# A change to a kernel

A Trainium2 kernel in raw Bass. Each change is traced through the code before it is run; then its result is given, and at the end why.

## The inputs

From the reference program:

~~~python
D_MODEL = 1024
BATCH = 1
SEQ = 256
DEPTH = 2
N_MIXERS = 4
ROPE_THETA = 500000.0
NORM_EPS = 1e-6
QBLK = 128
NEG_INF = -1e30
POS_BIG = 1e30
D_FF = ((-(-8 * D_MODEL // 3) + 255) // 256) * 256
NSA_HEAD_DIM = 64
NSA_HEADS = D_MODEL // NSA_HEAD_DIM
NSA_KV_HEADS = 4
CMP_LEN = 32
CMP_STRIDE = 16
CMP_HIDDEN = 4 * NSA_HEAD_DIM
SEL_LEN = 64
SEL_TOP = 16
NSA_WIN = 512
MLA_HEADS = 16
MLA_NOPE = 64
MLA_ROPE = 32
MLA_V = 64
MLA_Q_LORA = 768
MLA_KV_LORA = 256
SWA_HEADS = 16
SWA_KV_HEADS = 2
SWA_HEAD_DIM = 64
SWA_WIN = 128
DIFF_HEAD_DIM = 64
DIFF_HEADS = D_MODEL // (2 * DIFF_HEAD_DIM)
kernel_name = "hybrid_nsa_mla_swa_diff_interleaved"
~~~

The reference program's inputs, by name, type and shape:

~~~text
x: float32 [1, 256, 1024]
positions: int32 [1, 256]
ln_mix_pre: float32 [2, 1024]
ln_mix_post: float32 [2, 1024]
ln_ffn_pre: float32 [2, 1024]
ln_ffn_post: float32 [2, 1024]
ffn_w_gate: float32 [2, 1024, 2816]
ffn_w_up: float32 [2, 1024, 2816]
ffn_w_down: float32 [2, 2816, 1024]
nsa_w_in: float32 [1, 1024, 2608]
nsa_cmp_pe_k: float32 [1, 32, 64]
nsa_cmp_w1_k: float32 [1, 2048, 256]
nsa_cmp_w2_k: float32 [1, 256, 64]
nsa_cmp_pe_v: float32 [1, 32, 64]
nsa_cmp_w1_v: float32 [1, 2048, 256]
nsa_cmp_w2_v: float32 [1, 256, 64]
nsa_w_out: float32 [1, 1024, 1024]
mla_w_in: float32 [1, 1024, 1056]
mla_q_norm: float32 [1, 768]
mla_kv_norm: float32 [1, 256]
mla_w_q_up: float32 [1, 768, 1536]
mla_w_kv_up: float32 [1, 256, 2048]
mla_w_out: float32 [1, 1024, 1024]
swa_w_in: float32 [0, 1024, 1280]
swa_sinks: float32 [0, 16]
swa_w_out: float32 [0, 1024, 1024]
diff_w_in: float32 [0, 1024, 3072]
diff_lam_q1: float32 [0, 64]
diff_lam_k1: float32 [0, 64]
diff_lam_q2: float32 [0, 64]
diff_lam_k2: float32 [0, 64]
diff_subln: float32 [0, 128]
diff_w_out: float32 [0, 1024, 1024]
~~~

## The kernel

This version passes the check below. Parts that the changes do not touch are left out, as marked.

~~~python
import math
from contextlib import ExitStack
import concourse.bass as bass
from concourse import mybir
from concourse.alu_op_type import AluOpType as ALU
F32 = mybir.dt.float32
F32R = mybir.dt.float32r
I32 = mybir.dt.int32
ACT = mybir.ActivationFunctionType
AX = mybir.AxisListType
P = 128
SEQ, D, F = 256, 1024, 2816
T = SEQ // P
# ... lines 14 to 16 left out
HD = 64
HEADS = 16
QUAD = 4
TURNS = HEADS // QUAD
UNITS = T * QUAD
KVW = 256
CMP_STRIDE, CMP_LEN = 16, 32
NCMP = SEQ // CMP_STRIDE - 1
CROWS = QUAD * NCMP
CK = CMP_LEN * HD // P
GATES = 3 * HEADS
NOPE, ROPE = 64, 32
# ... lines 29 to 33 left out
SLOT = 2048
# ... lines 35 to 38 left out
def two_pi_parts():
    parts, rest = [], TWO_PI
    for _ in range(3):
        unit = 2.0 ** (math.floor(math.log2(rest)) - 7)
        part = math.floor(rest / unit) * unit
# ... lines 44 to 52 left out
NSA_OUT = NSA_Q1 + 3 * (TURNS - 1)
# ... lines 54 to 60 left out
class Tally:
    def __init__(self, eng, sem):
        self.eng, self.sem, self.n = eng, sem, 0
    def link(self, ins):
        ins.then_inc(self.sem, 1)
        self.n += 1
        self.eng.wait_ge(self.sem, self.n)
def trunk(nc, x, positions, inv_freq, gains, lat_gain, nsa_w_in, pe_k, pe_v, w1_k, w1_v, w2_k, w2_v, nsa_w_out,
          mla_w_in, w_q_up, w_kv_up, mla_w_out, w_gate_up, w_down, out):
    with ExitStack() as ctx:
# ... lines 71 to 73 left out
        def sem(name):
            if name not in sems:
                sems[name] = ctx.enter_context(nc.semaphore(name))
            return sems[name]
# ... lines 78 to 120 left out
        blockmask = sb("blockmask", [P, QUAD])
# ... lines 122 to 142 left out
        w2 = w2_.rearrange("p (v c n) -> p v c n", v=2, c=2)
        vbd = vbd_.rearrange("p (g n) -> p g n", g=TURNS)
# ... lines 145 to 147 left out
        hidcT_rep = hidcT_[:, 2 * CROWS:].rearrange("p (c g i n) -> p c g i n", c=2, g=TURNS, i=QUAD)
# ... lines 149 to 165 left out
        bank = [ctx.enter_context(nc.psum_tensor(f"bank{i}", [P, 512], F32)) for i in range(8)]
        def rows(w, c0, n, cols):
            return w[c0 * P:(c0 + n) * P, cols].rearrange("(c p) n -> p c n", p=P)
# ... lines 169 to 172 left out
        def home(n):
            for first in (FFN0, MLA_IN, FFN1):
                if first <= n < first + 2:
                    return more_hi[n - first], more_lo[n - first]
            if n in (NSA_OUT, MLA_OUT + 3):
                return part_hi, part_lo
            s = (n - 1) % 3 if NSA_OUT < n < NSA_OUT + 4 else n % 3
            return w_hi[s], w_lo[s]
# ... lines 181 to 192 left out
        def split_hi(act, n, width, turn=None, part=None):
            s, (hi, _), cols = n % 3, home(n), piece(width, part)
            if part != 1:
                act.wait_ge(loaded[s], 16 * (n // 3 + 1) if turn is None else turn * 16 + 16 * (n // 3 + 1))
                if turn is not None:
                    act.wait_ge(weights_used, at(n, turn, -2))
                elif n in (FFN0, FFN0 + 1):
                    act.wait_ge(sem("nsa_out"), T * TURNS + 1)
                elif n in (FFN1, FFN1 + 1):
                    act.wait_ge(sem("mla_out"), T * TURNS + 1)
                elif n >= 3:
                    act.wait_ge(weights_used, used_before(n))
            ins = act.activation(hi[:, cols], raw[s][:, cols], ACT.Copy)
            if part != 0:
                ins.then_inc(hi_ready, 1)
        def split_lo(dve, n, width, turn=None, part=None):
            s, (hi, lo), cols = n % 3, home(n), piece(width, part)
            if part != 1:
                dve.wait_ge(hi_ready, at(n, turn, 1))
            ins = dve.tensor_tensor(lo[:, cols], raw[s][:, cols], hi[:, cols].bitcast(F32), ALU.subtract)
            if part != 0:
                ins.then_inc(lo_ready, 1)
        def take(pe, n, turn=None):
            pe.wait_ge(lo_ready, at(n, turn, 1))
# ... lines 217 to 220 left out
        def project(pe, n, dst, chunks, width, first=0, total=KC, base=0, ts=range(T), done=True):
            hi, lo = home(n)
            for c in range(chunks):
                for t in ts:
                    tok = slice(t * P, (t + 1) * P)
# ... lines 226 to 232 left out
        def project_down(pe, n, stat_hi, stat_lo, t, chunks=range(2), stop=False):
            hi, lo = home(n)
            for c in chunks:
                for half in range(2):
                    at_ = c * D + half * 512
# ... lines 238 to 241 left out
        def wait_used(eng, n, turn=None):
# ... lines 243 to 265 left out
        def post_root(tally, s, t, n):
# ... lines 267 to 271 left out
            for half in range(2):
# ... lines 273 to 277 left out
                ins = act.activation(squares, acc(s, t, half)[:], ACT.Square, accum_out=stat(s, t, 4 + half))
                if t == 0 and half == 0:
                    ins.then_inc(sem("half_squared"), 1)
# ... lines 281 to 289 left out
        def gained(dve, s, t, n):
# ... lines 291 to 296 left out
            for half in ((1, 0) if t == 0 else (0, 1)):
# ... lines 298 to 300 left out
                dve.tensor_tensor(u[:, t, cols], acc(s, t, half)[:], gain[:, g, cols],
                                  ALU.mult).then_inc(sem(f"gained{s}"), 1)
        inverted, inverses = [0], {}
        def invert(tally, root_, total, width, rest=EPS, done=None):
# ... lines 305 to 312 left out
            ins = dve.tensor_tensor(root_, root_, b, ALU.mult)
            if done is None:
                tally.link(ins)
            else:
                ins.then_inc(done, 1)
# ... lines 318 to 322 left out
        def post_norm(tally, s, t, go_on=True):
            dve = tally.eng
            dve.wait_ge(sem(f"gained{s}"), 2 * t + 2)
            for half in range(2):
                cols = slice(half * 512, (half + 1) * 512)
                dve.scalar_tensor_tensor(h[:, t, cols], u[:, t, cols], stat(s, t, 7), h[:, t, cols],
                                         ALU.mult, ALU.add).then_inc(sem(f"h_ready{s}"), 1)
# ... lines 330 to 332 left out
        def pre_norm(dve, s, t, half):
            wait_gain(dve, 2 * s)
            cols = slice(half * 512, (half + 1) * 512)
            dve.tensor_tensor(u[:, t, cols], h[:, t, cols], gain[:, 2 * s % 4, cols],
                              ALU.mult).then_inc(sem(f"u_ready{s}"), 1)
# ... lines 338 to 416 left out
        def piece_lo(dve, s, j):
            dst, src = piece_views(j, act_lo)
            hi, _ = piece_views(j, act_hi)
            dve.wait_ge(sem(f"o{s}_hi"), j + 1)
            dve.tensor_tensor(dst, src, hi.bitcast(F32), ALU.subtract).then_inc(sem(f"o{s}_lo"), 1)
# ... lines 422 to 425 left out
        def rope(tally, view, half, c, s, shape, last_sem=None):
# ... lines 427 to 439 left out
            tally.link(dve.tensor_tensor(tmp(0), x1, c, ALU.mult))
            tally.link(dve.tensor_tensor(tmp(1), x2, s, ALU.mult))
            tally.link(dve.tensor_tensor(tmp(2), x2, c, ALU.mult))
            tally.link(dve.tensor_tensor(tmp(3), x1, s, ALU.mult))
            tally.link(dve.tensor_tensor(x1, tmp(0), tmp(1), ALU.subtract))
            ins = dve.tensor_tensor(x2, tmp(2), tmp(3), ALU.add)
            if last_sem is None:
                tally.link(ins)
            else:
                ins.then_inc(last_sem, 1)
        def heads_table(tab, heads, step):
            a = tab[:, 0:T, 0:16:step]
            return a.unsqueeze(2).to_broadcast([P, T, heads, 16 // step])
        block = ctx.enter_context(nc.Block())
        @block.sync
        def _(sp):
            def load(n, src, turn=None):
                s = n % 3
                if n >= 3:
                    sp.wait_ge(lo_ready, at(n, turn, -2))
                chunks, width = src.shape[1], src.shape[2]
                dst = raw[s][:, 0:chunks * width].rearrange("p (c n) -> p c n", c=chunks)
                sp.dma_start(dst, src).then_inc(loaded[s], 16)
            def load_ffn(base, layer):
                def gate_up(n, j, half, turn=None):
                    load(n, rows(w_gate_up[layer], 4 * half, 4, bass.ds(j * 2 * FB, 2 * FB)), turn)
                def down(n, j, turn=None):
                    load(n, w_down[layer][bass.ds(j * FB, FB), :].rearrange("(c p) n -> p c n", p=P), turn)
# ... lines 468 to 474 left out
            def block_cols(lo, n):
                return slice(lo, lo + n)
            sp.dma_start(h[:, 0, :], x[0:P, :]).then_inc(sem("x_loaded0"), 16)
            sp.dma_start(gain[:, 0, :], gains[0:1, :].to_broadcast([P, D])).then_inc(sem("first_gain_loaded"), 16)
            for b in range(3):
                for half in range(2):
                    load(NSA_KV + 2 * b + half, rows(nsa_w_in, 4 * half, 4, block_cols(D + 512 * b, 512)))
                    if b == 0 and half == 0:
                        sp.dma_start(h[:, 1, :], x[P:2 * P, :]).then_inc(sem("x_loaded1"), 16)
            load(NSA_GATES, rows(nsa_w_in, 0, KC, block_cols(D + 6 * KVW, GATES)))
            for first, w in ((NSA_W1K, w1_k), (NSA_W1V, w1_v)):
                for half in range(2):
                    load(first + half, rows(w, 8 * half, 8, block_cols(0, 256)))
            def load_q(n, cols, turn=None):
                for k in range(3):
                    load(n + k, rows(nsa_w_in, 3 * k, (3, 3, 2)[k], cols), turn)
            load_q(NSA_Q0, block_cols(0, KVW))
            with sp.Fori(0, TURNS - 1) as turn:
                load_q(NSA_Q1, bass.ds((turn + 1) * KVW, KVW), turn)
            for m in range(4):
                load(NSA_OUT + m, rows(nsa_w_out, 4 * (m // 2), 4, block_cols(512 * (m % 2), 512)))
            load_ffn(FFN0, 0)
            for b in range(2):
                for half in range(2):
                    load(MLA_IN + 2 * b + half, rows(mla_w_in, 4 * half, 4, block_cols(512 * b, 512)))
            load(MLA_IN + 4, rows(mla_w_in, 0, KC, block_cols(D, ROPE)))
            def load_up(n, q_cols, kv_cols, turn=None):
                for k in range(2):
                    load(n + k, rows(w_q_up, 3 * k, 3, q_cols), turn)
                load(n + 2, rows(w_kv_up, 0, KVC, kv_cols), turn)
            load_up(MLA_UP0, block_cols(0, QUAD * DK), block_cols(0, QUAD * 2 * HD))
            with sp.Fori(0, TURNS - 1) as turn:
                load_up(MLA_UP1, bass.ds((turn + 1) * (QUAD * DK), QUAD * DK),
                        bass.ds((turn + 1) * (QUAD * 2 * HD), QUAD * 2 * HD), turn)
            for m in range(4):
                load(MLA_OUT + m, rows(mla_w_out, 4 * (m // 2), 4, block_cols(512 * (m % 2), 512)))
            load_ffn(FFN1, 1)
            for t in range(T):
                for half in range(2):
                    sp.wait_ge(sem("h_ready3"), 2 * t + half + 1)
                    cols = slice(half * 512, (half + 1) * 512)
# ... lines 516 to 518 left out
        def _(pool):
            pool.memset(eps[:], EPS).then_inc(sem("eps"), 1)
            pool.dma_start(pos_i[:], positions).then_inc(sem("pos_loaded"), 16)
            pool.dma_start(invf[:], inv_freq.to_broadcast([P, 16])).then_inc(sem("pos_loaded"), 16)
# ... lines 523 to 526 left out
            def load_gain(i, layer):
                pool.dma_start(gain[:, i, :], gains[4 * layer + i:4 * layer + i + 1, :].to_broadcast([P, D])) \
# ... lines 529 to 531 left out
            for v, w in enumerate((w2_k, w2_v)):
                pool.dma_start(w2[:, v, :, :], w.rearrange("(c p) n -> p c n", p=P)).then_inc(sem("w2_loaded"), 16)
# ... lines 534 to 536 left out
            pool.memset(blockmask[:], 1.0).then_inc(sem("masks0"), 1)
            pool.wait_ge(sem("masks0"), 4)
            pool.affine_select(out=mask[:, P:SEQ], in_=mask[:, P:SEQ], compare_op=ALU.is_ge, fill=NEG, base=0,
                               pattern=[[-1, P]], channel_multiplier=1).then_inc(sem("masks"), 1)
            for t in range(T):
                base = t * P - (CMP_LEN - 1)
                pool.affine_select(out=cmask[:, t, :], in_=cmask[:, t, :], compare_op=ALU.is_ge, fill=NEG, base=base,
                                   pattern=[[-CMP_STRIDE, NCMP]], channel_multiplier=1).then_inc(sem("masks"), 1)
                pool.affine_select(out=anyvalid[:, t:t + 1], in_=anyvalid[:, t:t + 1], compare_op=ALU.is_ge,
                                   fill=0.0, base=base, pattern=[[0, 1]],
                                   channel_multiplier=1).then_inc(sem("masks"), 1)
            pool.affine_select(out=blockmask[:], in_=blockmask[:], compare_op=ALU.is_ge, fill=0.0, base=0,
                               pattern=[[-NCMP, QUAD]], channel_multiplier=1).then_inc(sem("blockmask0"), 1)
            pool.wait_ge(sem("blockmask0"), 1)
            pool.affine_select(out=blockmask[:], in_=blockmask[:], compare_op=ALU.is_ge, fill=0.0, base=NCMP - 1,
                               pattern=[[NCMP, QUAD]], channel_multiplier=-1).then_inc(sem("masks"), 1)
            for a in (qT[:], kT, kcT, cT, vbd):
                pool.memset(a, 0.0).then_inc(sem("padded"), 1)
            pool.wait_ge(sem("padded"), 5)
            pool.memset(c2T[0][HD:P, :, SEQ - 1:SEQ], 0.0).then_inc(sem("padded"), 1)
            pool.wait_ge(sem("padded"), 6)
# ... lines 558 to 560 left out
            for i, used in enumerate(("u_ready0", "h_ready0", "u_ready1", "h_ready1")):
                pool.wait_ge(sem(used), 2 * T)
                load_gain(i, 1)
                if i == 1:
                    pool.dma_start(lat_g[:], lat_gain.to_broadcast([P, D])).then_inc(sem("lat_gain_loaded"), 16)
        @block.tensor
        def _(pe):
# ... lines 568 to 577 left out
            def ffn(base, s, turned):
# ... lines 579 to 614 left out
                take(pe, n + 2)
# ... lines 616 to 621 left out
            def first_block(s, n, turned=0):
                for b in range(turned, 2):
                    turn_half(s, 0, b)
                for t in range(T):
                    for k in range(KC):
                        if k % 4 == 0:
                            pe.wait_ge(sem(f"u{s}_lo"), 2 * t + k // 4 + 1)
                            if t == 0:
                                take(pe, n + k // 4)
# ... lines 631 to 634 left out
                        (hi, lo), c, tok = home(n + k // 4), k % 4, slice(t * P, (t + 1) * P)
                        last = product(pe, bank[t][:], act_hi[:, k, tok], act_lo[:, k, tok],
                                       hi[:, c * 512:(c + 1) * 512], lo[:, c * 512:(c + 1) * 512],
# ... lines 638 to 644 left out
            def scores(m, unit):
                nsa = m == "nsa"
                branches, rows_ = (2, P) if nsa else (1, DK)
                turn, n = divmod(unit, UNITS)
                t, i = divmod(n, QUAD)
                if i == 0:
                    pe.wait_ge(sem(f"{m}_qT"), turn * T * 2 + 2 * (t + 1))
                    if not nsa:
                        pe.wait_ge(sem("mla_kT"), turn * T * 2 + 2 * (t + 1))
                keys = (t + 1) * P
                q = queries[m][turn % 2][0:rows_, i, t * P:(t + 1) * P]
                dst = bank[n % 2][:, 0:branches * keys]
                if nsa:
                    k = kT[0:rows_, turn, :].rearrange("p (b s) -> p b s", b=2)[:, :, 0:keys]
                    dst = dst.rearrange("p (b s) -> p b s", b=2)
                else:
                    k = mkT[0:rows_, turn % 2, i, 0:keys]
                pe.matmul(dst, q, k, start=True, stop=True).then_inc(sem(f"{m}_scores"), 1)
            def values(m, unit):
                nsa = m == "nsa"
# ... lines 665 to 670 stand in the diff
                    for kt in range(t + 1):
                        p = pT[:, n % 2, (b * (t + 1) + kt) * P:(b * (t + 1) + kt + 1) * P]
                        if nsa:
                            v = vsw[:, kt, b, turn * HD:(turn + 1) * HD]
                        else:
                            v = mv[:, kt, turn * KVW + i * HD:turn * KVW + (i + 1) * HD]
                        last = pe.matmul(bank[4 if t == 0 else 7][:, b * KVW + i * HD:b * KVW + (i + 1) * HD],
                                         p, v, start=kt == 0, stop=kt == t)
                last.then_inc(sem(f"{m}_values"), 1)
            def cmp_scores(turn):
                if turn > 0:
                    pe.wait_ge(sem("cmp_taken"), turn * T)
                for t in range(T):
                    for i in range(QUAD):
                        at_ = t * 64 + i * NCMP
                        last = pe.matmul(bank[5][:, at_:at_ + NCMP], queries["nsa"][turn % 2][:, i, t * P:(t + 1) * P],
                                         kcT[:, turn * NCMP:(turn + 1) * NCMP], start=True, stop=True)
                last.then_inc(sem("cmp_scores"), 1)
            def cmp_turn(turn):
                pe.wait_ge(sem("cmp_exp"), turn + 1)
                for t in range(T):
                    last = pe.transpose(bank[5][0:CROWS, (1 + t) * P:(2 + t) * P], cs[:, t, 0:CROWS], ident[:])
                last.then_inc(sem("cmp_turned"), 1)
            def cmp_values(turn):
                pe.wait_ge(sem("cmp_probsT"), turn + 1)
                for t in range(T):
                    last = pe.matmul(bank[5][:, t * KVW:(t + 1) * KVW], cT[:, t * P:(t + 1) * P], vbd[:, turn, :], start=True,
                                     stop=True)
                last.then_inc(sem("cmp_values"), 1)
            def attend(m, turn, fill):
                nsa = m == "nsa"
                branches = 2 if nsa else 1
                def turn_probs(n):
                    t, i = divmod(n, QUAD)
                    if turn < TURNS - 1 and 2 <= n < (6 if nsa else UNITS):
                        pe.wait_ge(sem(f"{m}_qT"), (turn + 1) * T * 2 + min(n - 1, 4))
                        if n > 5:
                            pe.wait_ge(sem("mla_kT"), (turn + 1) * T * 2 + n - 5)
                    if turn < TURNS - 1:
                        turn_next(m, turn + 1, n)
                    pe.wait_ge(sem(f"{m}_exp"), turn * UNITS + n + 1)
                    for b in range(branches * (t + 1)):
                        last = pe.transpose(bank[2 + n % 2][:, b * P:(b + 1) * P],
                                            places[m][(turn * UNITS + n) % 3][:, b * P:(b + 1) * P], ident[:])
                    last.then_inc(sem(f"{m}_turned"), 1)
                for n in range(UNITS):
                    unit = turn * UNITS + n
                    pe.wait_ge(sem(f"{m}_masked"), unit + 1)
                    if unit + 2 < TURNS * UNITS:
                        scores(m, unit + 2)
                    fill(n, 0)
                    turn_probs(n)
                    fill(n, 1)
                    if unit > 0:
                        values(m, unit - 1)
                    if nsa:
                        if n == 3:
                            cmp_scores(turn)
                        if n == 5:
                            cmp_turn(turn)
                        if n == 6:
                            cmp_values(turn)
                    fill(n, 2)
# ... lines 734 to 764 left out
            def kv_block(b):
                for half in range(2):
                    take(pe, NSA_KV + 2 * b + half)
# ... lines 768 to 771 left out
            for v in range(2):
                for t in range(T):
                    for g in range(4):
                        src = kvc[:, t, (v * 4 + g) * 2 * HD:(v * 4 + g + 1) * 2 * HD]
# ... lines 776 to 782 left out
            def compress(v, n, dst):
                for half in range(2):
                    take(pe, n + half)
                    hi, lo = home(n + half)
                    for c in range(8):
                        k = 8 * half + c
                        last = product(pe, dst, blk_hi[:, k, :], blk_lo[:, k, :], hi[:, c * 256:(c + 1) * 256],
                                       lo[:, c * 256:(c + 1) * 256], k == 0, k == CK - 1)
                    last.then_inc(weights_used, 1)
            compress(0, NSA_W1K, bank[1][0:CROWS, 0:256])
            pe.wait_ge(sem("ks_roped"), 1)
            pe.wait_ge(sem("c2T_v"), 1)
            for b in range(2):
                for t in range(T):
                    for g in range(QUAD):
                        lo = b * KVW + g * HD
                        last = pe.transpose(bank[(3, 4, 5, 0)[2 * b + t]][0:HD, g * P:(g + 1) * P],
                                            kstage[:, t, lo:lo + HD], ident[:])
# ... lines 801 to 803 left out
            compress(1, NSA_W1V, bank[7][0:CROWS, 0:256])
            def turn_hidc(v):
                pe.wait_ge(sem("gelu_done"), v + 1)
                for c in range(2):
                    last = pe.transpose(bank[2 + v][:, c * 64:c * 64 + CROWS], hidc[0:CROWS, v, c * P:(c + 1) * P],
                                        ident[0:CROWS, 0:CROWS])
# ... lines 810 to 812 left out
            project_rows(NSA_Q0, [bank[6][:, t * KVW:(t + 1) * KVW] for t in range(T)], [3, 3, 2], KVW)
            pe.wait_ge(sem("kT_out"), 1)
            turn_hidc(1)
            pe.wait_ge(sem("hidcT_out"), 1)
            pe.wait_ge(sem("w2_loaded"), 32)
            pe.wait_ge(sem("kT_out"), 4)
# ... lines 819 to 831 stand in the diff
                    tile, c = divmod(k, 3)
                    if t == 0 and c == 0:
                        take(pe, first + tile)
                    (hi, lo), tok, cols = home(first + tile), slice(t * P, (t + 1) * P), slice(c * KVW, (c + 1) * KVW)
                    last = product(pe, bank[6][:, t * KVW:(t + 1) * KVW], act_hi[:, k, tok], act_lo[:, k, tok],
                                   hi[:, cols], lo[:, cols], k == 0, k == KC - 1)
                    if j == 2 * KC - 1:
                        last.then_inc(weights_used, 3)
            pe.wait_ge(sem("nsa_roped"), 1)
            for part in range(4):
                turn_queries("nsa", 0, part, bank[2 + part // 2][:, part % 2 * 256:part % 2 * 256 + 256])
            pe.wait_ge(sem("nsa_q_out"), T)
# ... lines 844 to 855 stand in the diff
                        first = (0, 3, 6, 8, 12, 16)[n - 1]
                        some = (2, 2, 1, 2, 2)[n - 1]
                        last = (3, 6, 8, 12, 16)[n - 1]
                        q_part(NSA_Q1 + 3 * turn + 3, range(first, first + some) if at_ == 0 else range(first + some, last))
                return fill
            def out_product(n, s, t, k, half):
                (hi, lo), tok = home(n + half + 2 * (k // 4)), slice(t * P, (t + 1) * P)
                cols = slice(k % 4 * 512, (k % 4 + 1) * 512)
                return product(pe, acc(s, t, half)[:], act_hi[:, k, tok], act_lo[:, k, tok], hi[:, cols],
                               lo[:, cols], k == 0, k == KC - 1)
            def wait_lo(pe, s, j):
                pe.wait_ge(sem(f"o{s}_lo"), j + 1)
            def early_output(n, m, s, turn):
                first = {"nsa": ((3, 0, 0), (4, 0, 1), (5, 0, 2), (6, 0, 3)),
                         "mla": ((3, 0, 0), (3, 0, 1), (4, 0, 2), (4, 0, 3), (5, 1, 0), (5, 1, 1), (6, 1, 2), (6, 1, 3))}[m]
                then = {"nsa": ((2, 0, 4), (3, 0, 5), (6, 1, 0), (7, 1, 1), (7, 1, 2), (7, 1, 3)),
                        "mla": ((2, 0, 4), (3, 0, 5), (4, 1, 4), (5, 1, 5))}[m]
                def fill(step, at_):
                    if turn == TURNS - 2 and step == (0 if m == "nsa" else 1) and at_ == 1:
# ... lines 875 to 877 left out
                    if turn == TURNS - 1 and step == 0 and at_ == 0:
                        pe.wait_ge(sem(f"{m}_out"), T * (TURNS - 2) + 2)
                        turn_piece(pe, s, 1)
                    if turn == TURNS - 1 and step == 1 and at_ == 1:
                        wait_lo(pe, s, 1)
                    if turn == TURNS - 1 and step == 7 and at_ == 2:
                        pe.wait_ge(sem(f"{m}_out"), T * (TURNS - 1) + 2)
                        turn_piece(pe, s, 2)
                        turn_piece(pe, s, 3)
                    if at_ == 2:
                        for step_, half, k in first if turn == TURNS - 2 else then:
                            if step_ == step:
                                if k % 4 == 0:
                                    take(pe, n + half + 2 * (k // 4))
                                if k == 0:
                                    wait_lo(pe, s, 0)
                                if k == 4:
                                    wait_lo(pe, s, 1)
                                out_product(n, s, 0, k, half)
                return fill
            def output(n, m, s):
                values(m, TURNS * UNITS - 1)
                take(pe, n + 3)
# ... lines 901 to 916 left out
                turn_half(s + 1, 0, 0)
                wait_lo(pe, s, 4)
                for half in range(2):
                    for k in range(4, KC):
                        last = out_product(n, s, 1, k, half)
# ... lines 922 to 929 stand in the diff
                attend("nsa", turn, early_output(NSA_OUT, "nsa", 0, turn))
            output(NSA_OUT, "nsa", 0)
            ffn(FFN0, 1, 2)
            first_block(2, MLA_IN)
            def turn_latents(t, b):
# ... lines 935 to 942 left out
            take(pe, MLA_IN + 2)
# ... lines 944 to 946 left out
            take(pe, MLA_IN + 3)
            project(pe, MLA_IN + 3, [bank[2][:], bank[3][:]], 4, 512, 4)
            take(pe, MLA_IN + 4)
# ... lines 950 to 954 left out
            def up_part(n, width, c, first, total, base, done, dst=(5, 6)):
                for t in range(T):
                    (hi, lo), k, tok, cols = home(n), first + c, slice(t * P, (t + 1) * P), slice(c * width, (c + 1) * width)
                    last = product(pe, bank[dst[t]][:, 0:width], lat_hi[:, base + k, tok], lat_lo[:, base + k, tok],
                                   hi[:, cols], lo[:, cols], k == 0, k == total - 1)
                if done:
                    last.then_inc(weights_used, 1)
            def up_q(first, k):
                tile, c = divmod(k, 3)
                if c == 0:
                    take(pe, first + tile)
                up_part(first + tile, QUAD * DK, c, 3 * tile, QC, 0, c == 2)
            def up_kv(first, c, dst=(5, 6)):
                if c == 0:
                    take(pe, first + 2)
# ... lines 970 to 1014 left out
        def _(act):
# ... lines 1016 to 1058 left out
            def attend(m, turn, first=None, splits=None):
# ... lines 1060 to 1062 left out
                def exps(unit):
# ... lines 1064 to 1066 left out
                    act.wait_ge(sem(f"{m}_masked"), unit + 1)
                    for b in range(branches):
                        v = places[m][unit % 3][:, b * keys:(b + 1) * keys]
                        ins = act.activation(v, v, ACT.Exp, bias=nmax[:, unit % 3, b:b + 1], scale=scale,
                                             accum_out=rsum[:, t, i, b + 1:b + 2])
                    ins.then_inc(sem(f"{m}_exp"), 1)
# ... lines 1073 to 1075 left out
                def probs(n):
                    t = n // QUAD
                    width = branches * (t + 1) * P
                    act.wait_ge(sem(f"{m}_turned"), turn * UNITS + n + 1)
                    copy(pT[:, n % 2, 0:width], bank[2 + n % 2][:, 0:width]).then_inc(sem(f"{m}_probsT"), 1)
                def cmp_probs():
                    act.wait_ge(sem("cmp_turned"), turn + 1)
                    copy(cT[0:CROWS, :], bank[5][0:CROWS, P:3 * P]).then_inc(sem("cmp_probsT"), 1)
# ... lines 1084 to 1171 left out
            for t in range(T):
                act.wait_ge(sem("c_turned"), t + 1)
                src = bank[6 + t][:].rearrange("p (g s) -> p g s", g=4)
                copy(c2T[0][0:HD, :, t * P:(t + 1) * P], src[0:HD]).then_inc(sem("c2T_k_half"), 1)
# ... lines 1176 to 1193 left out
            act.wait_ge(sem("padded"), 6)
            for k in range(2):
                act.wait_ge(sem("k_turned"), k + 1)
                copy(kT[0:HD, :, k * P:(k + 1) * P], bank[(3, 4)[k]][0:HD, :].rearrange("p (g s) -> p g s", g=QUAD)) \
                    .then_inc(sem("kT_out"), 1)
            act.activation(hidc[0:CROWS, 0, :], bank[1][0:CROWS, 0:256], ACT.Gelu_apprx_tanh) \
# ... lines 1200 to 1203 left out
            copy(hidcT, bank[2][:, 0:128].rearrange("p (c n) -> p c n", c=2)[:, :, 0:CROWS]) \
                .then_inc(sem("hidcT_out"), 1)
            wait_used(act, NSA_W1V + 1)
            split_hi(act, 13, 2 * KVW)
            act.activation(hidc[0:CROWS, 1, :], bank[7][0:CROWS, 0:256], ACT.Gelu_apprx_tanh) \
# ... lines 1209 to 1211 left out
            for c in range(2):
                src = bank[3][:, c * 64:c * 64 + CROWS].rearrange("p (g n) -> p g n", g=TURNS)
                copy(hidcT_rep[:, c], src.unsqueeze(2).to_broadcast([P, TURNS, QUAD, NCMP])) \
                    .then_inc(sem("hidcT_out"), 1)
# ... lines 1216 to 1223 left out
            copy(kcT[0:HD, :], bank[5][0:HD, 0:CROWS]).then_inc(sem("kcT_out"), 1)
            q_out("nsa", 1, NSA_Q1 + 2)
            def splits_0(n):
                if n < 2:
                    split_hi(act, NSA_Q1 + 4 + n, (3, 2)[n] * KVW)
                if n in (6, 7):
                    split_hi(act, NSA_Q1 + n, 3 * KVW)
            def splits_1(n):
                if n == 0:
                    split_hi(act, NSA_Q1 + 8, 2 * KVW)
                if n in (3, 4):
                    split_hi(act, NSA_OUT, SLOT, part=n - 3)
            def splits_2(n):
                if n in (1, 2):
                    split_hi(act, NSA_OUT + 1, SLOT, part=n - 1)
                if n in (4, 5):
                    split_hi(act, NSA_OUT + 2, SLOT, part=n - 4)
            def splits_3(n):
                if n in (3, 4):
                    split_hi(act, NSA_OUT + 3, SLOT, part=n - 3)
            split_hi(act, NSA_Q1 + 3, 3 * KVW)
            attend("nsa", 0, NSA_Q1 + 3, splits_0)
            attend("nsa", 1, NSA_Q1 + 6, splits_1)
            attend("nsa", 2, None, splits_2)
            attend("nsa", 3, None, splits_3)
            output_norm_ffn(0, NSA_OUT, FFN0)
# ... lines 1250 to 1304 left out
            def splits_0(n):
# ... lines 1306 to 1314 left out
            def splits_2(n):
                if n in (1, 2):
                    split_hi(act, MLA_OUT + 1, SLOT, part=n - 1)
                if n in (4, 5):
                    split_hi(act, MLA_OUT + 2, SLOT, part=n - 4)
# ... lines 1320 to 1332 left out
        def _(dve):
# ... lines 1334 to 1372 left out
            def masked(m, unit):
                nsa = m == "nsa"
                branches = 2 if nsa else 1
                scale = SEL_SCALE if nsa else MLA_SCALE
                n = unit % UNITS
                t, i = divmod(n, QUAD)
                keys = (t + 1) * P
                dve.wait_ge(sem(f"{m}_scores"), unit + 1)
                dve.memset(waited[:], 0.0)
                for b in range(branches):
                    ins = dve.tensor_tensor_reduce(places[m][unit % 3][:, b * keys:(b + 1) * keys],
                                                   bank[n % 2][:, b * keys:(b + 1) * keys],
                                                   mask[:, SEQ - keys:SEQ], 1.0, NEG * 2, ALU.add, ALU.max,
                                                   smax[:, unit % 3, b:b + 1])
                chain.link(ins)
                dve.tensor_scalar(nmax[:, unit % 3, 0:branches], smax[:, unit % 3, 0:branches], -scale, None,
                                  ALU.mult).then_inc(sem(f"{m}_masked"), 1)
            def cmp_masked(turn):
                dve.wait_ge(sem("cmp_scores"), turn + 1)
                src = bank[5][:, 0:T * 64].rearrange("p (t n) -> p t n", t=T)[:, :, 0:CROWS]
                chain.link(dve.tensor_tensor(c4, src.rearrange("p t (i n) -> p t i n", i=QUAD),
                                             cmask[:].unsqueeze(2).to_broadcast([P, T, QUAD, NCMP]), ALU.add))
                chain.link(dve.tensor_reduce(cmax, c4, AX.X, ALU.max))
                dve.tensor_tensor(c4, c4, cmax.unsqueeze(3).to_broadcast([P, T, QUAD, NCMP]), ALU.subtract) \
                    .then_inc(sem("cmp_masked"), 1)
            def out_factors(m, turn, t):
                dve.wait_ge(sem(f"{m}_exp"), turn * UNITS + QUAD * (t + 1))
# ... lines 1400 to 1407 left out
                chain.link(dve.tensor_tensor(f, f, gates[:, t, turn * 3 * QUAD:(turn + 1) * 3 * QUAD], ALU.mult))
                chain.link(dve.tensor_scalar(fac[:, t, :, 0], fac[:, t, :, 0], anyvalid[:, t:t + 1], None, ALU.mult))
            def by_head(a):
                return a.rearrange("p (i n) -> p i n", i=QUAD)
            def factor(t, b):
                return fac[:, t, :, b:b + 1].to_broadcast([P, QUAD, HD])
            def taken(m, turn, t):
                o = bank[4 if t == 0 else 7]
                dve.wait_ge(sem(f"{m}_values"), turn * UNITS + QUAD * (t + 1))
                if m == "mla":
                    dve.tensor_tensor(by_head(u[:, t, turn * KVW:(turn + 1) * KVW]), by_head(o[:, 0:KVW]), factor(t, 1),
                                      ALU.mult).then_inc(sem("mla_out"), 1)
                    return
                f = fac[:, t, :, 1:3].rearrange("p i b -> p b i").unsqueeze(3).to_broadcast([P, 2, QUAD, HD])
                dve.tensor_tensor(o_tmp[:, 0:2, :].rearrange("p b (i n) -> p b i n", i=QUAD),
                                  o[:].rearrange("p (b i n) -> p b i n", b=2, i=QUAD), f, ALU.mult) \
                    .then_inc(sem("nsa_taken"), 1)
            def out_cmp(m, turn, t):
# ... lines 1426 to 1428 left out
                dve.tensor_tensor(by_head(o_tmp[:, 2, :]), by_head(bank[5][:, t * KVW:(t + 1) * KVW]), factor(t, 0),
                                  ALU.mult).then_inc(sem("cmp_taken"), 1)
            def out_sum(m, turn, t):
                if m == "mla":
                    return
                dve.wait_ge(sem("nsa_taken"), turn * T + t + 1)
                chain.link(dve.tensor_tensor(o_tmp[:, 0, :], o_tmp[:, 0, :], o_tmp[:, 1, :], ALU.add))
# ... lines 1436 to 1445 stand in the diff
                            out_sum(m, turn - 1, 0)
                        if n == 2:
                            out_factors(m, turn - 1, 1)
                        if n == 3:
                            taken(m, turn - 1, 1)
                            out_cmp(m, turn - 1, 1)
                        if n == 4:
                            out_sum(m, turn - 1, 1)
                    if nsa and n == 4:
                        cmp_masked(turn)
                    if n == 6:
                        out_factors(m, turn, 0)
                        taken(m, turn, 0)
                    if turn == TURNS - 1 and n == 7:
                        out_cmp(m, turn, 0)
                        out_sum(m, turn, 0)
                    if turn < TURNS - 2 and n == (7 if nsa else 5):
                        rotate(m, turn + 2)
                    if turn == TURNS - 2 and n == (2 if nsa else 3):
                        piece_lo(dve, s, 0)
                    if turn == TURNS - 1 and n == 2:
                        piece_lo(dve, s, 1)
                    splits(n)
# ... lines 1469 to 1490 left out
            for t in range(T):
                ins = dve.tensor_scalar(stat(0, t, 2), pre_scale(0, t), -1.0, None, ALU.mult)
                ins.then_inc(sem("gate_scale"), 1)
# ... lines 1494 to 1496 left out
            chain.link(dve.tensor_tensor(a0, pos_f[:].unsqueeze(2).to_broadcast([P, T + 1, 16]),
# ... lines 1498 to 1508 left out
            dve.tensor_scalar(a1, a2, -1.0, math.pi / 2, ALU.mult, ALU.add).then_inc(sem("angles"), 1)
# ... lines 1510 to 1513 left out
            def block_sum(v):
                src = c2T[v]
                starts = src[:, :, 0:CMP_STRIDE * NCMP].rearrange("p g (n l) -> p l g n", l=CMP_STRIDE)
                for half in range(2):
                    part = src[:, :, CMP_STRIDE * half:CMP_STRIDE * (half + NCMP)] \
                        .rearrange("p g (n l) -> p l g n", l=CMP_STRIDE)[:, 0:CMP_STRIDE:2]
                    dst = blkf[:, half * 8 * CROWS:(half + 1) * 8 * CROWS].rearrange("p (c g n) -> p c g n", c=8, g=4)
                    pe_ = peT[:, v, 8 * half:8 * half + 8].unsqueeze(2).unsqueeze(3).to_broadcast([P, 8, 4, NCMP])
                    ins = dve.tensor_tensor(dst, part, pe_, ALU.add)
                ins.then_inc(sem("blk_sum"), 1)
# ... lines 1524 to 1533 left out
            for t in range(T):
                dve.wait_ge(sem("c_turned"), T + t + 1)
                src = bank[t][:].rearrange("p (g s) -> p g s", g=4)
                dve.tensor_copy(c2T[1][0:HD, :, t * P:(t + 1) * P], src[0:HD])
                skip = 1 if t == 0 else 0
                dve.tensor_copy(c2T[1][HD:P, :, t * P + skip - 1:(t + 1) * P - 1], src[HD:P, :, skip:]) \
# ... lines 1540 to 1544 left out
            view = kstage.rearrange("p t (i n) -> p t i n", n=HD)
# ... lines 1546 to 1556 left out
            dve.wait_ge(sem("padded"), 6)
            for k in range(2, 4):
                dve.wait_ge(sem("k_turned"), k + 1)
                dve.tensor_copy(kT[0:HD, :, k * P:(k + 1) * P],
                                bank[(5, 0)[k - 2]][0:HD, :].rearrange("p (g s) -> p g s", g=QUAD)) \
                    .then_inc(sem("kT_out"), 1)
            split_lo(dve, 11, 3 * KVW)
            split_lo(dve, 12, 3 * KVW)
            split_lo(dve, 13, 2 * KVW)
            rotate("nsa", 0)
            split_lo(dve, NSA_Q1, 3 * KVW)
            split_lo(dve, NSA_Q1 + 1, 3 * KVW)
# ... lines 1569 to 1586 stand in the diff
                if n < 3:
                    split_lo(dve, NSA_Q1 + 6 + n, (3, 3, 2)[n] * KVW)
                if n == 7:
                    split_lo(dve, NSA_OUT, SLOT, part=0)
            def splits_2(n):
                if n == 0:
                    split_lo(dve, NSA_OUT, SLOT, part=1)
                if n in (4, 5):
                    split_lo(dve, NSA_OUT + 1, SLOT, part=n - 4)
                if n == 7:
                    split_lo(dve, NSA_OUT + 2, SLOT, part=0)
            def splits_3(n):
                if n == 0:
# ... lines 1600 to 1606 stand in the diff
            output_norm_ffn("nsa", 0, NSA_OUT, FFN0)
            ffn(FFN0, 1)
            split_lo(dve, MLA_IN + 1, SLOT)
            boundary_dve(chain, 1, FFN0 + 3 * STEPS - 1)
            split_lo(dve, MLA_IN + 2, SLOT)
            split_lo(dve, MLA_IN + 3, SLOT)
            dve.wait_ge(sem("lat_gain_loaded"), 16)
            def latents_gained(t, b):
                dve.wait_ge(sem("lat_squared"), 2 * b + t + 1)
                dve.tensor_tensor(lat[:, t, 512 * b:512 * (b + 1)], bank[2 * b + t][:], lat_g[:, 512 * b:512 * (b + 1)],
                                  ALU.mult).then_inc(sem("lat_ready"), 1)
# ... lines 1618 to 1632 left out
            for t in range(T):
                for part, width in enumerate((QLAT, KVLAT)):
# ... lines 1635 to 1637 left out
                    dve.tensor_tensor(lat_root(t, part), lat_root(t, part), pre_scale(2, t),
                                      ALU.mult).then_inc(sem("lat_inverted"), 1)
            dve.wait_ge(sem("lat_out"), T)
            rope(chain, lat[:, :, D:D + ROPE], 16, cos[:, 0:T, :], sin[:, 0:T, :], [T, 16])
            for t in range(T):
                for a in range(2):
                    ins = dve.tensor_copy(mk[:, a, t, :, NOPE:],
                                          lat[:, t, D:D + ROPE].unsqueeze(1).to_broadcast([P, QUAD, ROPE]))
            ins.then_inc(sem("mla_out"), 1)
# ... lines 1647 to 1653 left out
            def splits_0(n):
# ... lines 1655 to 1661 left out
            def splits_2(n):
                if n in (0, 1):
                    split_lo(dve, MLA_OUT, SLOT, part=n)
                if n in (4, 5):
                    split_lo(dve, MLA_OUT + 1, SLOT, part=n - 4)
                if n == 7:
                    split_lo(dve, MLA_OUT + 2, SLOT, part=0)
# ... lines 1669 to 1721 left out
~~~

## The check

Each version is built for the chip and then run in the instruction-level simulator with its race detector on. The run must end, and the outputs must be finite and agree with the reference within bounds. A version can fail by a data race, a semaphore race, a deadlock, NaN or inf, wrong values, a read of memory that it has not written, or a refusal by the build. The simulator fills memory that was never written with NaN and refuses most reads of bytes that still belong to an earlier tile. The race detector takes semaphore waits and drains, with what follows from them, as order. Queue order serves between TensorE's matmuls and transposes, except in the row-tile case below; on another engine it does not order a compute instruction's write after an earlier compute instruction's read, whatever the distance. It also counts as data races, when nothing orders them, two engines on one PSUM bank and 32-partition quadrant, reads included; two matmuls from different row tiles of one tiling mode into one bank and quadrant; and two Pool instructions in which different Q7 cores both read or both write the same 16 partitions, the cores being counted from each operand's start partition. A wait on an engine's compute instruction covers its earlier compute instructions. Most reads of SBUF or PSUM bytes last written under another tensor's name are refused, padding included.

## Change 1, to the kernel above

~~~diff
--- before.py
+++ after.py
@@ -665,6 +665,8 @@
                 turn, n = divmod(unit, UNITS)
                 t, i = divmod(n, QUAD)
                 pe.wait_ge(sem(f"{m}_probsT"), unit + 1)
+                if nsa and unit == QUAD:
+                    pe.wait_ge(sem("nsa_out"), 1)
                 if i == 0 and turn > 0:
                     pe.wait_ge(sem("nsa_taken" if nsa else "mla_out"), turn * T + t - (1 if nsa else 0))
                 for b in range(2 if nsa else 1):
@@ -819,13 +821,14 @@
             for c in range(2):
                 last = pe.matmul(bank[4][0:CROWS, 0:HD], hidcT[:, c, :], w2[:, 0, c, :], start=c == 0, stop=c == 1)
             last.then_inc(sem("kcmp_done"), 1)
-            pe.wait_ge(sem("hidcT_out"), 3)
-            for g in range(TURNS):
-                for c in range(2):
-                    rep = hidcT_rep[:, c, g, :, :].rearrange("p i n -> p (i n)")
-                    last = pe.matmul(bank[7][0:CROWS, g * HD:(g + 1) * HD], rep, w2[:, 1, c, :], start=c == 0,
-                                     stop=c == 1)
-            last.then_inc(sem("vcmp_done"), 1)
+            def block_values():
+                pe.wait_ge(sem("hidcT_out"), 3)
+                for g in range(TURNS):
+                    for c in range(2):
+                        rep = hidcT_rep[:, c, g, :, :].rearrange("p i n -> p (i n)")
+                        last = pe.matmul(bank[7][0:CROWS, g * HD:(g + 1) * HD], rep, w2[:, 1, c, :], start=c == 0,
+                                         stop=c == 1)
+                last.then_inc(sem("vcmp_done"), 1)
             def q_part(first, products):
                 for j in products:
                     t, k = divmod(j, KC)
@@ -844,12 +847,15 @@
             q_part(NSA_Q1, range(KC))
             pe.wait_ge(sem("kcmp_roped"), 1)
             pe.transpose(bank[5][0:HD, 0:CROWS], kcs[0:CROWS, :], ident[0:CROWS, 0:CROWS]).then_inc(sem("kcmp_turned"), 1)
+            pe.wait_ge(sem("padded"), 6)
+            scores("nsa", 0)
+            scores("nsa", 1)
             q_part(NSA_Q1, range(KC, 2 * KC))
-            pe.wait_ge(sem("nsa_out"), 1)
             pe.wait_ge(sem("kcT_out"), 1)
-            pe.wait_ge(sem("padded"), 6)
             def q_fill(turn):
                 def fill(n, at_):
+                    if turn == 0 and at_ == 0 and n == 0:
+                        block_values()
                     if at_ == 0 and n == 1:
                         pe.wait_ge(sem("nsa_q_out"), (turn + 2) * T)
                     if 1 <= n <= 5 and at_ in (0, 2):
@@ -922,8 +928,6 @@
                     last.then_inc(weights_used, 1)
                     if half == 0:
                         turn_half(s + 1, 0, 1)
-            scores("nsa", 0)
-            scores("nsa", 1)
             for turn in range(TURNS - 2):
                 attend("nsa", turn, q_fill(turn))
             for turn in range(TURNS - 2, TURNS):
@@ -1436,10 +1440,11 @@
                 dve.wait_ge(sem("cmp_taken"), turn * T + t + 1)
                 dve.tensor_tensor(u[:, t, turn * KVW:(turn + 1) * KVW], o_tmp[:, 0, :], o_tmp[:, 2, :], ALU.add) \
                     .then_inc(sem("nsa_out"), 1)
-            def attend(m, turn, splits):
+            def attend(m, turn, splits, early=0):
                 nsa, s = m == "nsa", 0 if m == "nsa" else 2
                 for n in range(UNITS):
-                    masked(m, turn * UNITS + n)
+                    if n >= early:
+                        masked(m, turn * UNITS + n)
                     if turn > 0:
                         if n == 0:
                             out_cmp(m, turn - 1, 0)
@@ -1569,18 +1574,23 @@
             dve.wait_ge(sem("kcmp_done"), 1)
             chain.link(dve.tensor_copy(kcs[0:CROWS, :], bank[4][0:CROWS, 0:HD]))
             rope(chain, kcs[0:CROWS, :], 8, cos[0:CROWS, T, 0:16:2], sin[0:CROWS, T, 0:16:2], [8], sem("kcmp_roped"))
-            dve.wait_ge(sem("vcmp_done"), 1)
-            dve.wait_ge(sem("masks"), 2 * T + 2)
-            for g in range(TURNS):
-                ins = dve.tensor_tensor(
-                    vbd[0:CROWS, g, :].rearrange("p (i n) -> p i n", i=QUAD),
-                    bank[7][0:CROWS, g * HD:(g + 1) * HD].unsqueeze(1).to_broadcast([CROWS, QUAD, HD]),
-                    blockmask[0:CROWS, :].unsqueeze(2).to_broadcast([CROWS, QUAD, HD]), ALU.mult)
-            ins.then_inc(sem("nsa_out"), 1)
-            dve.wait_ge(sem("masks"), 2 * T + 2)
             split_lo(dve, NSA_Q1 + 2, 2 * KVW)
+            masked("nsa", 0)
+            masked("nsa", 1)
+            masked("nsa", 2)
             rotate("nsa", 1)
+            def block_values():
+                dve.wait_ge(sem("vcmp_done"), 1)
+                dve.wait_ge(sem("masks"), 2 * T + 2)
+                for g in range(TURNS):
+                    ins = dve.tensor_tensor(
+                        vbd[0:CROWS, g, :].rearrange("p (i n) -> p i n", i=QUAD),
+                        bank[7][0:CROWS, g * HD:(g + 1) * HD].unsqueeze(1).to_broadcast([CROWS, QUAD, HD]),
+                        blockmask[0:CROWS, :].unsqueeze(2).to_broadcast([CROWS, QUAD, HD]), ALU.mult)
+                ins.then_inc(sem("nsa_out"), 1)
             def splits_0(n):
+                if n == 3:
+                    block_values()
                 if n in (0, 2, 3):
                     split_lo(dve, NSA_Q1 + 3 + (n + 1) // 2, (3, None, 3, 2)[n] * KVW)
             def splits_1(n):
@@ -1600,7 +1610,7 @@
                     split_lo(dve, NSA_OUT + 2, SLOT, part=1)
                 if n in (6, 7):
                     split_lo(dve, NSA_OUT + 3, SLOT, part=n - 6)
-            attend("nsa", 0, splits_0)
+            attend("nsa", 0, splits_0, 3)
             attend("nsa", 1, splits_1)
             attend("nsa", 2, splits_2)
             attend("nsa", 3, splits_3)
~~~

### Trace

1. Hunks in order.
 - PE `values`: for nsa unit 4, adds `wait_ge(sem("nsa_out"), 1)`.
 - PE: the vcmp matmuls (`hidcT_rep`, `w2[:,1]` into bank 7) become `block_values()`.
 - PE: `padded` 6, `scores("nsa",0)` and `scores("nsa",1)` (banks 0 and 1) now precede the second half of `q_part`. The early `nsa_out` wait goes. `q_fill` calls `block_values()` at turn 0, n=0, at_=0.
 - PE: the two old `scores` calls go.
 - DVE `attend` gains `early`, which skips `masked` for n below it.
 - DVE: the `vbd` block moves to `splits_0(3)`. `masked` 0, 1 and 2 go before `rotate("nsa",1)`. The waits on `vcmp_done` and on `masks` move with the block.
 - DVE: turn 0 runs with `early=3`.

2. Moved scores, operands. `scores(0)` has i=0 and waits `nsa_qT` >= 2. The four `turn_queries` were issued earlier on PE. The printed DVE stretch from `rotate("nsa",0)` to the new code copies no qT, so the copies fall to the left-out ACT lines ahead of the kcT copy. Even if they followed it, `kcmp_turned` is signalled before `scores`. kT needs `kT_out` 4, waited before the kcmp matmuls. Rows 64 to 127 of qT and kT are Pool memsets, and `pe.wait_ge(sem("padded"), 6)` stands just before `scores`.

3. Moved scores, banks. Bank 0 last held the fourth k transpose, read by DVE with `kT_out`; the wait for 4 covers it. Bank 1 held `compress(0,...)`, read by ACT's Gelu; `gelu_done` was waited in `turn_hidc(0)`. The second `q_part` half stays in bank 6, columns 256 to 511. Two score matmuls in other banks between its halves cannot touch bank 6 bits. Nothing collides on the printed lines.

4. Does `masked(0)` read `mask` before Pool has filled it, now that its `masks` wait is gone? It reads `mask[:,128:256]`. DVE earlier executes `dve.wait_ge(sem("padded"), 6)` before its kT copies. Pool raises `padded` after all the `affine_select` instructions, and a wait on an engine's compute instruction covers its earlier compute instructions. Ordered.

5. Start-up progress. PE issues kcmp, then `q_part` first half. At k=6 it takes NSA_Q1+2. DVE does kcs, rope, then `split_lo(NSA_Q1+2)`, with no wait on `vcmp_done` in front any more. PE passes `kcmp_roped`, transposes, issues scores 0 and 1, then j=8..15, where t=1 needs no take. `kcT_out` comes from ACT after `kcmp_turned`.

6. Does `masked(2)` before `rotate("nsa",1)` form a cycle? `masked(2)` needs `nsa_scores` 3. PE at n=0 waits only `nsa_masked` 1 and issues `scores(2)` into bank 0, before `fill(0,0)` and before `turn_next`. DVE therefore gets scores 3, finishes `masked(2)` and goes to rotate. Rotate needs ACT's turn-1 `q_out`, fed by the already issued q_part half. ACT runs it before its attend and needs no later DVE work on the printed lines. The rotated queries then serve PE's `turn_next`. No cycle.

7. Loop of turn 0. DVE n=0: `split_lo(NSA_Q1+3)`, its hi made by ACT before attend. n=1: nothing. n=2: `split_lo(NSA_Q1+4)`. n=3: `masked(3)` needs scores 4, issued at PE n=1 after `nsa_masked` 2; then `block_values` needs `vcmp_done`, issued at PE n=0; then `split_lo(NSA_Q1+5)`. PE takes these tiles at n=1, 2 and 3 and needs DVE steps 0, 2 and 3. At PE n=5, `values(4)` needs `nsa_out` 1, given at DVE n=3. Each dependency points back. Units 0 to 7 are each masked once: 0, 1, 2 early and 3 to 7 in the loop, so `nsa_masked` reaches 8.

8. Bank 7. `block_values` on PE waits `hidcT_out` 3; ACT's Gelu of bank 7 precedes the copies that raise it. Four column groups run one after another, each with its own start and stop, so a start clearing the bank's bits harms no open sum. DVE reads after `vcmp_done`. The next printed PE write is `values(4)`, where t=1; units 0 to 3 use bank 4. Is unit 4 the unit guarded? `unit == QUAD` is 4, and the wait precedes its matmuls. Bank 4 itself held kcmp, read by DVE before `kcmp_roped`, which PE has waited. The destination of `turn_next` is left out; its waits at n=2..5 match four parts at n=0..3, the place unseen.

9. `vbd` is filled at DVE n=3 and first read by `cmp_values(0)` at PE n=6, later than the `nsa_out` wait at n=5. Its zero padding was covered by `padded`. The count on `nsa_out` is unchanged: 1, then the eight `out_sum` increments, all on DVE, the first in turn 1. The wait for 1 can be met only by the block's increment.

10. Reuse of the three-deep slots. `masked(3)` overwrites `places[0]`, `smax` slot 0 and `nmax` slot 0. It waits scores 4, issued on PE after `turn_probs(0)`, which waited `nsa_exp` 1 and read the slot. Among the attention units, slots 0 to 2 are first used by units 0 to 2. Rotate now comes after masked, but turn+2 is already rotated at n=7 with places live, so a shared rope temporary is unlikely.

11. Same-engine write after read: the last add of the kcmp rope reads `tmp(2)` and `tmp(3)` without a chain link. Rotate's writes come after `masked(0)` waited scores 1, issued by PE after `kcmp_roped`. Covered.

12. `masked` and the exps now write `places`, `smax`, `nmax` and `rsum` while PE may still read `hidcT_rep` and `w2[:,1]`. The allocations are in left-out lines; an overlap would be a race, but no printed line shows one. `block_values` itself waits `hidcT_out` 3, and `w2_loaded` 32 was waited.

13. Forecast: the version should pass. The riskiest new access is the late `vbd` block on bank 7 beside attention values, closed by `if nsa and unit == QUAD: pe.wait_ge(sem("nsa_out"), 1)`. The moved mask read is closed by DVE's `padded` 6. The remaining doubt is a hidden overlap of buffers, which would show as a data race.

Verdict before the run: it passes the check (chance of passing: 82 in 100).

### Result

The version failed with a data race.

~~~text
PsumBankConflict: PSUM bank conflict (core 0): PE WRITE(bank3) and the earlier Activation READ(bank3) both use PSUM bank 3, partitions 0-31, and nothing orders them: the earlier instruction is Activation instruction #56 and engine PE is only synchronized with Activation instructions through #54.
Prior Instruction I-3096 : ACT Activation out=[dt.float32@big_set+9384:[[10240, 128], [1, 240]]] in=[dt.float32@bank3_set+64:[[512, 128], [15, 4], [0, 4], [1, 15]], 0, 1, 0] func=ActivationFunctionType.Copy  update:S[hidcT_out]++1
Current Instruction I-774 :  PE Matmult out=[dt.float32@bank3_set:[[512, 64], [1, 128]]] in=[dt.float32@ident_set:[[128, 128], [1, 128]], dt.float32@qs_set+384:[[768, 128], [1, 64]]] start_tensor_calc=True stop_tensor_calc=True is_transpose=True tile_size=(128, 64) tile_position=(0, 0) 
~~~

## Trying a fix

The Activation read of bank 3 is instruction #56: it starts at column 64, writes a [4, 4, 15] repeat and increments `hidcT_out`, so it is the c = 1 copy into `hidcT_rep`, which brings that count to 3. The PE write is a query transpose from `qs_set+384` into bank 3, so `turn_queries("nsa", 0, part, ...)` with part 2. PE is synchronized only through #54. Before the change, `pe.wait_ge(sem("hidcT_out"), 3)` stood ahead of these transposes; the change carried it off into `block_values()`, called only at n = 0 of turn 0. PE now has only count 1 of `hidcT_out`. The transposes need count 3 again, since both `hidcT_rep` copies read bank 3. Waiting just before them orders the bank and leaves the vcmp matmuls deferred. Part 0 and 1 use bank 2, whose copy count 1 covers.

~~~diff
--- before.py
+++ after.py
@@ -842,4 +842,5 @@
                         last.then_inc(weights_used, 3)
             pe.wait_ge(sem("nsa_roped"), 1)
+            pe.wait_ge(sem("hidcT_out"), 3)
             for part in range(4):
                 turn_queries("nsa", 0, part, bank[2 + part // 2][:, part % 2 * 256:part % 2 * 256 + 256])
~~~

Count 3 covers both repeat copies before any query transpose reaches bank 3. The wait adds no cycle: the copies depend on `turn_hidc(1)`, issued earlier on PE, and PE waited for the same count before these transposes in the passing version. No semaphore total changes. The remaining risk is a second fault hidden by this one, most likely a left-out buffer overlap between `hidcT_rep`, which lies in `big_set`, and the score buffers that are now written earlier. Chance of passing: 73 in 100.

The patched version passed the check.

The pass confirms that the restored count closes the bank 3 conflict and the check found no second fault behind it; the patched version was not run on a chip. It cures the fault and keeps the vcmp matmuls and the early scores where the change put them. It gives up a possible overlap of parts 0 and 1, which write bank 2, with the bank 3 copies; on the printed lines the wait could stand just before part 2.

## Why change 1 failed

The deciding rule is the check's own, and the Trainium skill's PSUM page has it too: two engines on one bank and quadrant must be ordered, whichever columns they touch. Before the change, a wait written for the vcmp operands supplied that order by its place alone.

That page reports a hardware collision error and wrong data when such accesses overlap. The transposes also overwrite columns 64 to 123, which ACT may still have to read, so a chip is exposed too; how often it would hit was not run.

The trace in hindsight. No step visited the bank 3 writes of `turn_queries`. Step 1 described the moved matmuls without naming their leading wait. Step 2 said only "The four `turn_queries` were issued earlier on PE". Step 8 took up `hidcT_out` 3 solely for bank 7 and its new place, and did not ask what the wait had served between its old and new positions.

The printed lines were enough: the diff shows the wait as removed, the transposes name `bank[2 + part // 2]`, and the ACT copies that raise the count name `bank[3]`.

Step 3's "Nothing collides" holds for the moved scores only. Step 13 wrongly forecast a pass: it named the wrong access as the riskiest and put the remaining doubt in hidden buffers alone; the patched version passed with those buffers untouched.

To carry over. When a block moves later on an engine, take each semaphore wait inside it and check every instruction between the old and new place for a bank or buffer that this wait had been releasing, above all PSUM banks that another engine reads before raising that semaphore.
